# A change to a kernel

A Trainium2 kernel in Tile. Each change is traced through the code before it is run; then its result is given, and at the end why.

## The inputs

From the reference program:

~~~python
D_MODEL = 1024
BATCH = 1
SEQ = 2048
DEPTH = 1
CHUNK = 64
Q_BLOCK = 128
EPS = 1e-6
D_MIX = D_MODEL
M_HEADS = 4
M_WIDTH = D_MIX // 2
M_HEAD_DIM = M_WIDTH // M_HEADS
CONV_WIDTH = 4
A_HEADS = 4
A_WIDTH = D_MIX - M_WIDTH
A_HEAD_DIM = A_WIDTH // A_HEADS
A_QK_DIM = A_HEAD_DIM // 2
IN_SIZES = (2 * M_WIDTH, M_WIDTH, M_WIDTH, M_HEADS, M_HEADS, A_WIDTH, A_WIDTH, A_WIDTH)
IN_COLS = sum(IN_SIZES)
IN_SPLITS = tuple(int(s) for s in np.cumsum(IN_SIZES)[:-1])
N_GROUPS = 4
EXPERTS_PER_GROUP = 8
N_EXPERTS = N_GROUPS * EXPERTS_PER_GROUP
TOP_K = 2
D_EXPERT = D_MODEL // 2
MOE_BLOCK = 256
kernel_name = 'hymba_mlstm_diffattn_hmoe_block'
_drawn_inputs = setup_inputs
def setup_inputs(seed: int = 0) -> dict:
    key = jax.random.key(seed)
    ks = jax.random.split(key, 24)
    nrm = jax.random.normal
    f32 = jnp.float32
    L = DEPTH
    gain = lambda k, n: 1.0 + 0.01 * nrm(k, (L, n), f32)
    return {
        'x': nrm(ks[0], (BATCH, SEQ, D_MODEL), f32),
        'norm1_w': gain(ks[1], D_MODEL),
        'w_in': nrm(ks[2], (L, D_MODEL, IN_COLS), f32) * D_MODEL ** -0.5,
        'b_igate': 0.1 * nrm(ks[3], (L, M_HEADS), f32),
        'b_fgate': jnp.linspace(3.0, 6.0, M_HEADS, dtype=f32)[None, :] + 0.1 * nrm(ks[4], (L, M_HEADS), f32),
        'conv_w': nrm(ks[5], (L, CONV_WIDTH, 2 * M_WIDTH), f32) * CONV_WIDTH ** -0.5,
        'conv_b': 0.01 * nrm(ks[6], (L, 2 * M_WIDTH), f32),
        'm_norm_w': gain(ks[7], M_HEAD_DIM),
        'q_norm_w': gain(ks[8], A_QK_DIM),
        'k_norm_w': gain(ks[9], A_QK_DIM),
        'lambda_q1': 0.1 * nrm(ks[10], (L, A_QK_DIM), f32),
        'lambda_k1': 0.1 * nrm(ks[11], (L, A_QK_DIM), f32),
        'lambda_q2': 0.1 * nrm(ks[12], (L, A_QK_DIM), f32),
        'lambda_k2': 0.1 * nrm(ks[13], (L, A_QK_DIM), f32),
        'a_norm_w': gain(ks[14], A_HEAD_DIM),
        'w_out': nrm(ks[15], (L, D_MIX, D_MODEL), f32) * D_MIX ** -0.5,
        'norm2_w': gain(ks[16], D_MODEL),
        'w_group': nrm(ks[17], (L, D_MODEL, N_GROUPS), f32) * D_MODEL ** -0.5,
        'b_group': 0.01 * nrm(ks[18], (L, N_GROUPS), f32),
        'w_expert': nrm(ks[19], (L, D_MODEL, N_EXPERTS), f32) * D_MODEL ** -0.5,
        'b_expert': 0.01 * nrm(ks[20], (L, N_EXPERTS), f32),
        'w_gate': nrm(ks[21], (L, N_EXPERTS, D_MODEL, D_EXPERT), f32) * D_MODEL ** -0.5,
        'w_up': nrm(ks[22], (L, N_EXPERTS, D_MODEL, D_EXPERT), f32) * D_MODEL ** -0.5,
        'w_down': nrm(ks[23], (L, N_EXPERTS, D_EXPERT, D_MODEL), f32) * D_EXPERT ** -0.5,
    }
def setup_inputs(seed=0):
    import zlib
    import numpy as np
    out = dict(_drawn_inputs(seed))
    spreads = {}
    factors = {'b_igate': 64.0,
     'conv_b': 4.506,
     'm_norm_w': 3.869,
     'q_norm_w': 5.106,
     'k_norm_w': 4.231,
     'lambda_q1': 5.857,
     'a_norm_w': 4.498,
     'norm2_w': 3.208,
     'b_group': 5.835,
     'b_expert': 4.807}
    for name, (base, spread) in spreads.items():
        noise = np.random.default_rng([zlib.crc32(name.encode()), seed]).standard_normal(out[name].shape)
        drawn = base * np.exp(spread * noise) if base else spread * noise
        out[name] = __import__('jax').numpy.asarray(drawn.astype(out[name].dtype))
    for name, factor in factors.items():
        out[name] = (out[name] * factor).astype(out[name].dtype)
    return out
~~~

## The kernel

This version passes the check below. Parts that the changes do not touch are left out, as marked.

~~~python
import math
import concourse.bass as bass
import concourse.tile as tile
from concourse import mybir
from concourse.bass import ds
F32 = mybir.dt.float32
F32R = mybir.dt.float32r
BF16 = mybir.dt.bfloat16
I32 = mybir.dt.int32
U32 = mybir.dt.uint32
AF = mybir.ActivationFunctionType
OP = mybir.AluOpType
AX = mybir.AxisListType
PSUM = bass.MemoryType.PSUM
DRAM = bass.MemoryType.DRAM
S, D = 2048, 1024
P = 128
NB = S // P
DC = D // P
H = 4
HD = 128
NE = 32
# ... lines 23 to 30 left out
SLOTS = 2048
# ... lines 32 to 35 left out
AHEAD = 3
# ... lines 37 to 53 left out
M, Q = P // 2, P // 4
NEG = -1e30
def block_kernel(tc, a, out):
    nc = tc.nc
    V, A, G, T = nc.vector, nc.scalar, nc.gpsimd, nc.tensor
    def split_h(dst, src, scale=1.0):
        return A.activation(dst, src, AF.Copy, scale=scale)
    def split_l(dst, src, h, scale=None):
        if scale is None:
            return V.tensor_tensor(dst, src, h.bitcast(F32), OP.subtract)
        else:
            return V.scalar_tensor_tensor(dst, src, scale, h.bitcast(F32), op0=OP.mult, op1=OP.subtract)
    def rsqrt(pool, src, scale, bias, nm):
        n = src.shape[1]
        z = pool.tile([P, n], F32, name=nm + "z", tag=nm + "z")
        V.tensor_scalar(z, src, scale, bias, op0=OP.mult, op1=OP.add)
        y = pool.tile([P, n], F32, name=nm + "y", tag=nm + "y")
        V.tensor_scalar(y.bitcast(I32), z.bitcast(I32), -0.5, float(0x5F3759DF), op0=OP.mult, op1=OP.add)
        V.tensor_scalar(z, z, -0.5, None, op0=OP.mult)
        t = pool.tile([P, n], F32, name=nm + "t", tag=nm + "t")
        for _ in range(3):
            if n == 1:
                V.tensor_scalar(t, y, z, y, op0=OP.mult, op1=OP.mult)
                V.tensor_scalar(y, t, 1.5, y, op0=OP.add, op1=OP.mult)
            else:
                V.tensor_tensor(t, y, y, OP.mult)
                V.tensor_tensor(t, t, z, OP.mult)
                V.scalar_tensor_tensor(y, t, 1.5, y, op0=OP.add, op1=OP.mult)
        return y
    def mm3(ps, xh, xl, wh, wl, start, stop):
        T.matmul(ps, xh, wh, start=start, stop=False)
        T.matmul(ps, xh, wl, start=False, stop=False)
        T.matmul(ps, xl, wh, start=False, stop=stop)
    def bcast(ap, n):
        return bass.AP(tensor=ap.tensor, offset=ap.offset, ap=[[0, P], [1, n]])
    def cols(ap, n):
        return bass.AP(tensor=ap.tensor, offset=ap.offset, ap=[[1, P], [P, n]])
    x, w_in = a["x"][0], a["w_in"][0]
    with tc.tile_pool(name="const", bufs=1) as cp, tc.tile_pool(name="dram", bufs=1, space=DRAM) as dp:
        hT_d = dp.tile([NB, P, 2, DC, P], F32, name="hT_d")
        q_d = dp.tile([H, 4, 2, 2, 64, 512], F32, name="q_d")
        k_d = dp.tile([H, 4, 2, 2, 64, 512], F32, name="k_d")
        v_d = dp.tile([S, 512], F32, name="v_d")
        cat_d = dp.tile([S, D], F32, name="cat_d")
        vrow_d = dp.tile([H * NB, P], F32, name="vrow_d")
        h2_d = dp.tile([S, D], F32, name="h2_d")
        tb_d = dp.tile([NE * SLOTS, 4], F32, name="tb_d")
        ident = cp.tile([P, P], F32, name="ident")
        before = cp.tile([P, P], BF16, name="before")
        nw = cp.tile([P, 2], F32, name="nw")
        cnt = cp.tile([P, NE], F32, name="cnt")
        cnti = cp.tile([1, 3 * NE + 1], I32, name="cnti")
        ids_at, n_at, n_of, n_max = 0, NE, 2 * NE, 3 * NE
        eid = {}
        keep = tc.tile_pool(name="keep", bufs=1, side="right")
        hs0 = keep.__enter__().tile([P, 2, 2, DC, P], F32R, name="hs0")
        front = tc.tile_pool(name="front", bufs=1, side="right")
        c1 = front.__enter__()
        cmask = c1.tile([P, P], F32, name="cmask")
        with tc.tile_pool(name="iota", bufs=1) as tp:
            jp = tp.tile([P, P], I32, name="jp")
            G.iota(jp, pattern=[[1, P]], base=0, channel_multiplier=-1)
            V.tensor_scalar(ident, jp, 0.0, None, op0=OP.is_equal)
            V.tensor_scalar(before, jp, 0.0, None, op0=OP.is_gt)
            V.tensor_scalar(cmask, jp, 0.0, NEG, op0=OP.is_lt, op1=OP.mult)
        qm = c1.tile([P, P], BF16, name="qm")
        V.memset(qm, 0.0)
        V.memset(qm[0:1, 0:64], NEG)
        km = c1.tile([P, P], BF16, name="km")
        V.memset(km, 0.0)
        V.memset(km[0:1, 64:128], 1.0)
        ones64 = c1.tile([64, P], F32, name="ones64")
        V.memset(ones64, 1.0)
        n1c = c1.tile([P, DC], F32, name="n1c")
        G.dma_start(n1c, cols(a["norm1_w"], DC))
        qw = c1.tile([P, 2], F32, name="qw")
        gb = c1.tile([P, 2, H], F32, name="gb")
        cw = c1.tile([P, 4, 2 * H], F32, name="cw")
        cb = c1.tile([P, 2 * H], F32, name="cb")
        neglam = c1.tile([P, 1], F32, name="neglam")
        for j, nm in enumerate(("q_norm_w", "k_norm_w")):
            for m in range(2):
                G.dma_start(qw[m * 64:(m + 1) * 64, j:j + 1], a[nm].rearrange("l d -> d l"))
        G.dma_start(gb[:, 0, :], bcast(a["b_igate"], H))
        G.dma_start(gb[:, 1, :], bcast(a["b_fgate"], H))
        mark = {}
        def after(later, earlier):
            tc.add_manual_dep(later.ins, earlier.ins.name,
                              mybir.DependencyInfo(mybir.DependencyClass.NoSync, mybir.DependencyReason.DATA),
                              reason="issue order")
        def later(ins):
            after(ins, mark["POOL"])
        def late_constants(lam4):
            for j, nm in enumerate(("m_norm_w", "a_norm_w")):
                later(G.dma_start(nw[:, j:j + 1], a[nm].rearrange("l d -> d l")))
            for j in range(4):
                later(G.dma_start(cw[:, j, :], a["conv_w"][0, j].rearrange("(c p) -> p c", p=P)))
            later(G.dma_start(cb, cols(a["conv_b"], 2 * H)))
            for j, nm in enumerate(("lambda_q1", "lambda_k1", "lambda_q2", "lambda_k2")):
                later(G.dma_start(lam4[:, j, :], bcast(a[nm], 64)))
        def lambdas(lam4):
            after(V.tensor_scalar(nw[:, 1:2], nw[:, 1:2], 1.0 - LAMBDA_INIT, None, op0=OP.mult), mark["DVE"])
            with tc.tile_pool(name="lam", bufs=1) as lp:
                lprod = lp.tile([P, 2, 64], F32, name="lprod")
                after(V.tensor_tensor(lprod, lam4[:, 0:4:2, :], lam4[:, 1:4:2, :], OP.mult), mark["DVE"])
                lsum = lp.tile([P, 2], F32, name="lsum")
                V.tensor_reduce(lsum, lprod, axis=AX.X, op=OP.add)
                A.activation(lsum, lsum, AF.Exp)
                V.scalar_tensor_tensor(neglam, lsum[:, 1:2], -LAMBDA_INIT, lsum[:, 0:1], op0=OP.add, op1=OP.subtract)
        def fill_table():
            with tc.tile_pool(name="fill", bufs=1) as fp:
                ft = fp.tile([P, P, 4], F32, name="ft")
                V.memset(ft, 0.0)
                G.iota(ft[:, :, 0].bitcast(I32), pattern=[[0, P]], base=1 << 20, channel_multiplier=0)
                G.iota(ft[:, :, 2].bitcast(I32), pattern=[[1, P]], base=S, channel_multiplier=0)
                tv = tb_d.rearrange("(p r j) c -> p r j c", p=P, j=P)
                for r in range(NE * SLOTS // P // P):
                    later(G.dma_start(tv[:, r], ft))
                zt = fp.tile([P, 256], F32, name="zt")
                V.memset(zt, 0.0)
                for c in range(4):
                    later(G.dma_start(out[S:OROWS, c * 256:(c + 1) * 256], zt))
# ... lines 176 to 203 left out
        with tc.tile_pool(name="wa", bufs=1) as wap, tc.tile_pool(name="sa", bufs=2) as sx, \
                tc.tile_pool(name="pa", bufs=1, space=PSUM) as pp:
            order = list(range(2, NB)) + [0, 1]
            XB = {}
            def load_x(p):
                XB[p] = sx.tile([P, D], F32, name="xt")
# ... lines 210 to 212 left out
            def norm_block(p):
                xt = XB[p]
                sq = sx.tile([P, D], BF16, name="sq", bufs=1)
                ss = sx.tile([P, 1], F32, name="ss")
                A.activation(sq, xt, AF.Square, accum_out=ss)
                mark["X"] = V.tensor_scalar(xt, xt, rsqrt(sx, ss, 1.0 / D, EPS, "rx"), None, op0=OP.mult)
# ... lines 219 to 234 left out
            with tc.tile_pool(name="wst", bufs=4, reuse_waits="tile") as sp:
                for j, (dst, src, n) in enumerate(pieces):
                    k = 2 if n > 4 else DC
                    for d in range(0, DC, k):
# ... lines 239 to 245 left out
                        if n == 256 and d % 4 == 0:
                            G.tensor_tensor(lo, st, hi.bitcast(F32), OP.subtract)
# ... lines 248 to 253 left out
            for p in range(NB):
# ... lines 255 to 269 left out
                for j in range(2):
                    ps = proj(j * 512, 512, "pq" if j == 0 else "pk")
                    A.activation(sq2[:, j, :], ps, AF.Square)
# ... lines 273 to 281 left out
                for j in range(2):
                    ps = proj(1024 + j * 260, 260, f"pv{j}")
                    A.activation(vt[:, j * 256:(j + 1) * 256], ps[:, :256], AF.Copy)
# ... lines 285 to 300 left out
                if p == 0:
                    one = sp.tile([P, 1], F32, name="one", bufs=1)
                    mark["POOL"] = G.tensor_copy(one, vt[:, :1])
# ... lines 304 to 323 left out
        sp = rr.__enter__()
# ... lines 325 to 338 left out
        def gates_a():
# ... lines 340 to 345 left out
            A.activation(t1, gf, AF.Abs)
            A.activation(t1, t1, AF.Exp, scale=-1.0)
            A.activation(t1, t1, AF.Ln, bias=1.0)
# ... lines 349 to 367 left out
        def gates_c():
# ... lines 369 to 378 left out
            A.activation(ir, vrow, AF.Exp, bias=mprev)
            V.tensor_scalar(em, mt, -1.0, math.log(4.0 * math.sqrt(128.0)), op0=OP.mult, op1=OP.add)
            A.activation(em, em, AF.Exp)
# ... lines 382 to 397 left out
        def load_hs(U):
# ... lines 399 to 402 left out
            for b in range(2):
                G.dma_start(HS[U][:, b], hT_d[2 * u + b])
        def load_qt(U):
# ... lines 406 to 409 left out
            for hl in range(2):
                for o in range(2):
                    G.dma_start(QT[U][hl * 64:(hl + 1) * 64, o],
                                q_d[r, u // 2, hl ^ o, :, :, u % 2 * 256:(u % 2 + 1) * 256].rearrange("m d t -> d m t"))
        def load_kv(B):
# ... lines 415 to 418 left out
            for hl in range(2):
                G.dma_start(KT[B][hl * 64:(hl + 1) * 64], k_d[r, sb, hl].rearrange("m d t -> d m t"))
            VA[B] = sp.tile([P, 4, HD], F32, name="va", bufs=5)
            nc.sync.dma_start(VA[B], v_d[sb * 512:(sb + 1) * 512, r * P:(r + 1) * P].rearrange("(b p) e -> p b e", p=P))
        def qk_atoms(U, j):
            r, u = divmod(U, 8)
            box = {}
            def mms(d0):
# ... lines 427 to 436 left out
                if d0 == DC - 2:
# ... lines 438 to 443 left out
                    A.activation(raw[:, 3:], ps, AF.Copy)
# ... lines 445 to 448 left out
                    A.activation(t, raw[:, 3:], AF.Identity, scale=cw[:, 3, c:c + 1], bias=cb[:, c:c + 1])
# ... lines 450 to 452 left out
                    A.activation(sl, t, AF.Tanh, scale=0.5)
# ... lines 454 to 460 left out
        def vo_atoms(g):
# ... lines 462 to 464 left out
            def mms(d0):
# ... lines 466 to 471 left out
                if d0 == DC - 2:
                    v1 = sp.tile([P, HD + 1], F32, name="v1")
                    G.memset(v1[:, HD:], 1.0)
                    A.activation(v1[:, :HD], ps[:, :HD], AF.Copy)
                    A.activation(unit(U)["tho"][:, b, :], ps[:, HD:], AF.Tanh, scale=0.5)
                    BLK.setdefault(g, {})["v1"] = v1
            return [lambda d0=d0: mms(d0) for d0 in (0, 2, 4, 6)]
        def score_atoms(g):
# ... lines 480 to 482 left out
            B = BLK.setdefault(g, {})
            width = [512 if c < sb else (b + 1) * P for c in range(nch)]
            def score(m, c):
# ... lines 486 to 511 left out
                for c2 in range(nch):
                    n = width[c2]
                    mark["ACT"] = A.activation(B["p", m][:, c2 * 512:c2 * 512 + n], B["sc", m, c2][:, :n], AF.Exp, bias=nm,
                                 scale=0.125, accum_out=B["rs"][:, m, c2:c2 + 1])
            return [lambda m=m, c=c: score(m, c) for m in range(2) for c in range(nch)]
        def combine_atoms(g):
            i = g % NB
            sb, b = divmod(i, 4)
            B = BLK[g]
# ... lines 521 to 529 left out
        def pv_atoms(g):
# ... lines 531 to 533 left out
            B = BLK[g]
            nb = [4 if c < sb else b + 1 for c in range(nch)]
            def turn(c):
# ... lines 537 to 542 left out
                if (c + i) % 2 == 0:
                    A.activation(aT[:, :n], pt[:, :n], AF.Copy)
                else:
                    V.tensor_copy(aT[:, :n], pt[:, :n])
            def pv(c):
# ... lines 548 to 553 left out
                if c == nch - 1:
                    un = unit(g // 2)
                    A.activation(un["ast"][:, g % 2, :], po, AF.Copy, scale=B["rv"][:, 0:1])
                    sqa = sp.tile([P, HD], BF16, name="sqa", bufs=1)
                    A.activation(sqa, un["ast"][:, g % 2, :], AF.Square, accum_out=un["nrm"][:, g % 2:g % 2 + 1])
# ... lines 559 to 562 left out
        def ml_atoms(g):
            r, i = divmod(g, NB)
            hc, U, b = g, g // 2, g % 2
            B = BLK.setdefault(g, {})
# ... lines 567 to 570 left out
            def decay():
                vb = sp.tile([P, P], F32, name="vb", bufs=3)
                nc.sync.dma_start(vb, bass.AP(tensor=vrow_d.tensor, offset=vrow_d.offset + hc * P, ap=[[0, P], [1, P]]))
                G.tensor_tensor(vb, vb, cmask, OP.add)
                A.activation(vb, vb, AF.Exp, bias=ucol[:, hc:hc + 1])
                B["dT"] = vb
            def smat():
# ... lines 578 to 583 left out
                A.activation(B["kw"], ps[:, P:2 * P], AF.Copy, scale=B["dT"][:, P - 1:P])
            def products():
# ... lines 586 to 602 left out
                else:
                    bq = sp.tile([P, w], F32, name="bq")
                    A.activation(bq, ps[:, :w], AF.Copy, scale=icol[:, hc:hc + 1])
                    V.tensor_tensor(num, ps[:, 2 * w:3 * w], bq, OP.add)
            return [decay, smat, products]
        def norms(U):
# ... lines 609 to 619 left out
            G.tensor_tensor(mst, mst, dd.unsqueeze(2).to_broadcast([P, 2, HD]), OP.mult)
            for b in range(2):
                sqa = sp.tile([P, HD], BF16, name="sqa", bufs=1)
                A.activation(sqa, mst[:, b, :], AF.Square, scale=0.5, accum_out=nrm[:, 2 + b:3 + b])
            ry = rsqrt(sp, nrm, 1.0 / HD, EPS, "rn")
            V.tensor_scalar(ry[:, 2:4], ry[:, 2:4], 0.5, None, op0=OP.mult)
            for j, (st, c0) in enumerate(((ast, 512 + r * P), (mst, r * P))):
                G.tensor_tensor(st, st, ry[:, 2 * j:2 * j + 2].unsqueeze(2).to_broadcast([P, 2, HD]), OP.mult)
# ... lines 628 to 659 left out
        def turn_cat(b, hf):
            pt = pp.tile([P, 512], F32, name="w", bufs=3)
            for j in range(4):
                c = b * D + (hf * 4 + j) * P
# ... lines 664 to 672 left out
        def first_sum(b):
            for n in range(2):
                c, x2 = slice(n * 512, (n + 1) * 512), R4[0][:, b * D + n * 512:b * D + (n + 1) * 512]
# ... lines 676 to 734 left out
        def load(slot, j, wg, wu, wd, queue=nc.sync):
# ... lines 736 to 742 left out
        def load_next(t, queue=nc.sync):
# ... lines 744 to 746 left out
            elif i < NE:
                load(t % RAWS, j, *(a[w][0, ds(eid[i], 1)].rearrange("o k n -> (o k) n") for w in ("w_gate", "w_up", "w_down")), queue)
# ... lines 749 to 769 left out
        with tc.tile_pool(name="oo", bufs=2, reuse_waits="tile") as sp, \
                tc.tile_pool(name="po", bufs=1, space=PSUM, reuse_waits="tile") as pp:
            NL = 8 + NE
            CT, XT, CH, RT = {}, {}, {}, {}
            def fetch_block(i):
                rows = slice(i * P, (i + 1) * P)
                CT[i] = sp.tile([P, D], F32, name="ct", bufs=1)
                nc.sync.dma_start(CT[i], cat_d[rows, :])
                XT[i] = sp.tile([P, D], F32, name="xt")
                nc.sync.dma_start(XT[i], x[rows, :])
            def turn_block(i, hf):
                pt = pp.tile([P, 4, P], F32, name="pt", bufs=2)
                for j in range(4):
                    T.transpose(pt[:, j, :], CT[i][:, (hf * 4 + j) * P:(hf * 4 + j + 1) * P], ident)
                ch = hs0[:, i % 2, :, hf * 4:hf * 4 + 4, :]
                split_cat(ch, pt, hf)
                CH[i, hf] = ch
            XT[0], XT[1] = R4[0][:, :D], R4[0][:, D:]
            fetch_block(2)
            n2b = sp.tile([P, D], F32, name="n2b", bufs=1)
            nc.sync.dma_start(n2b, bcast(a["norm2_w"], D))
            n2c = sp.tile([P, DC], F32, name="n2c", bufs=1)
            nc.sync.dma_start(n2c, cols(a["norm2_w"], DC))
            wr = sp.tile([P, DC, NL], F32, name="wr", bufs=1)
            V.memset(wr[:, :, NG:8], 0.0)
            nc.sync.dma_start(wr[:, :, :NG], a["w_group"][0].rearrange("(c p) n -> p c n", p=P))
            nc.sync.dma_start(wr[:, :, 8:], a["w_expert"][0].rearrange("(c p) n -> p c n", p=P))
            rb = sp.tile([P, NL], F32, name="rb", bufs=1)
            V.memset(rb[:, NG:8], -3e38)
            nc.sync.dma_start(rb[:, :NG], bcast(a["b_group"], NG))
            nc.sync.dma_start(rb[:, 8:], bcast(a["b_expert"], NE))
            io32 = sp.tile([P, NE], F32, name="io32", bufs=1)
            G.iota(io32, pattern=[[1, NE]], base=0, channel_multiplier=0, allow_small_or_imprecise_dtypes=True)
            base = sp.tile([P, NE], F32, name="base", bufs=1)
            G.iota(base, pattern=[[SLOTS, NE]], base=0, channel_multiplier=0, allow_small_or_imprecise_dtypes=True)
            m3 = sp.tile([NE, 3, NE], F32, name="m3", bufs=1)
            pcol = sp.tile([NE, 3], F32, name="pcol", bufs=1)
            G.iota(pcol[:, 0:1], pattern=[[0, 1]], base=0, channel_multiplier=1, allow_small_or_imprecise_dtypes=True)
            V.tensor_scalar(pcol[:, 1:2], pcol[:, 0:1], FIXED - 0.5, None, op0=OP.subtract)
            V.tensor_scalar(pcol[:, 2:3], pcol[:, 0:1], float(FIXED), 0.0, op0=OP.subtract, op1=OP.min)
            V.tensor_scalar(pcol[:, 2:3], pcol[:, 2:3], 1e6, None, op0=OP.mult)
            V.scalar_tensor_tensor(pcol[:, 2:3], pcol[:, 0:1], 1.0 / P, pcol[:, 2:3], op0=OP.mult, op1=OP.add)
            V.tensor_scalar(m3[:, 1, :], io32[:NE], FIXED - 0.5, None, op0=OP.is_gt)
            V.scalar_tensor_tensor(m3[:, 0, :], io32[:NE], pcol[:, 0:1], m3[:, 1, :], op0=OP.is_lt, op1=OP.mult)
            V.tensor_copy(m3[:, 2, :], ident[:NE, :NE])
            ones32 = sp.tile([NE, NE], F32, name="ones32", bufs=1)
            V.memset(ones32, 1.0)
            onesb = sp.tile([P, P], BF16, name="onesb", bufs=1)
            V.memset(onesb, 1.0)
            V.memset(cnt, 0.0)
            V.tensor_tensor(wr, wr, n2c.unsqueeze(2).to_broadcast([P, DC, NL]), OP.mult)
            wrs = sp.tile([P, DC, 2, NL], F32R, name="wrs", bufs=1)
            split_h(wrs[:, :, 0, :], wr)
            split_l(wrs[:, :, 1, :], wr, wrs[:, :, 0, :])
            fold = sp.tile([2 * NL, NL], F32, name="fold", bufs=1)
            V.tensor_tensor(fold, ident[:2 * NL, :NL], ident[:2 * NL, NL:2 * NL], OP.add)
            def add_half(i, py, n):
                c = slice(n * 512, (n + 1) * 512)
                V.tensor_tensor(XT[i][:, c], py[n], XT[i][:, c], OP.add)
            def finish_block(i, py):
                x2 = XT[i]
                if i > 1:
                    for n in range(2):
                        add_half(i, py, n)
                nc.sync.dma_start(out[i * P:(i + 1) * P, :], x2)
                R = RT[i] = {"h2": sp.tile([P, D], F32, name="h2", bufs=1), "ss": sp.tile([P, 1], F32, name="ss")}
                A.activation(R["h2"], x2, AF.Square, accum_out=R["ss"])
                R["ry"] = rsqrt(sp, R["ss"], 1.0 / D, EPS, "r2")
            def finish_half(i, py, n):
                c = slice(n * 512, (n + 1) * 512)
                if n == 0:
                    RT[i] = {"h2": sp.tile([P, D], F32, name="h2", bufs=1)}
                R = RT[i]
                add_half(i, py, n)
                R["ss", n] = sp.tile([P, 1], F32, name="ss")
                A.activation(R["h2"][:, c], XT[i][:, c], AF.Square, accum_out=R["ss", n])
                if n:
                    V.tensor_tensor(R["ss", 0], R["ss", 0], R["ss", 1], OP.add)
                    R["ry"] = rsqrt(sp, R["ss", 0], 1.0 / D, EPS, "r2")
                    nc.sync.dma_start(out[i * P:(i + 1) * P, :], XT[i])
            def turn_x2(i, hf):
                R = RT[i]
                pt = pp.tile([P, 4, P], F32, name="pt", bufs=2)
                for j in range(4):
                    T.transpose(pt[:, j, :], XT[i][:, (hf * 4 + j) * P:(hf * 4 + j + 1) * P], ident)
                hT = sp.tile([P, 4, 2, P], F32R, name="hT")
                split_h(hT[:, :, 0, :], pt)
                split_l(hT[:, :, 1, :], pt, hT[:, :, 0, :])
                R["hT", hf] = hT
            def normed(i):
                R = RT[i]
                if i < NB - 1:
                    V.scalar_tensor_tensor(R["h2"], XT[i], R["ry"], n2b, op0=OP.mult, op1=OP.mult)
                else:
                    A.activation(R["h2"], XT[i], AF.Copy, scale=R["ry"])
                    G.tensor_tensor(R["h2"], R["h2"], n2b, OP.mult)
                nc.sync.dma_start(h2_d[i * P:(i + 1) * P, :], R["h2"])
            def logits(i, d0, d1):
# ... lines 868 to 873 left out
                if d1 == DC:
                    R["lt"] = sp.tile([2 * NL, P], F32, name="lt")
                    A.activation(R["lt"], pl[:, :P], AF.Copy)
                    V.tensor_tensor(R["lt"], pl[:, P:], R["lt"], OP.add)
            def route_a(i):
# ... lines 879 to 914 left out
                A.activation(eg, lg[:, 0:NG], AF.Exp, bias=wg[:, 0:1], accum_out=wg[:, 1:2])
                A.activation(wg[:, 3:4], me[:, 1:2], AF.Exp, bias=wg[:, 2:3])
                R.update(wg=wg)
            def route_b(i):
# ... lines 919 to 921 left out
                T.matmul(pr[:, 0, :], before, R["ohb"], start=True, stop=True)
# ... lines 923 to 928 left out
                for k in (0, 2):
                    G.iota(en[:, :, k].bitcast(I32), pattern=[[0, 2]], base=i * P, channel_multiplier=1)
                V.memset(en[:, :, 3], 0.0)
                at = sp.tile([P, NE], F32, name="at")
                V.tensor_tensor(at, pr[:, 0, :], base, OP.add)
                V.tensor_tensor(base, pr[:, 1, :], base, OP.add)
# ... lines 935 to 937 left out
                posi = sp.tile([P, 2], I32, name="posi")
                V.tensor_copy(posi, pos)
                st = [G.indirect_dma_start(out=tb_d, out_offset=bass.IndirectOffsetOnAxis(ap=posi[:, j:j + 1], axis=0),
                                           in_=en[:, j, :], in_offset=None) for j in range(2)]
                tc.declare_no_dep(st[1].ins, st[0].ins, reason="slots of another expert")
                V.tensor_tensor(cnt, pr[:, 1, :], cnt, OP.add)
# ... lines 944 to 996 left out
            V.scalar_tensor_tensor(t3, cnt[:NE, None, :].to_broadcast([NE, 3, NE]), float(HEAVY), m3, op0=OP.is_gt, op1=OP.mult)
            oc = sp.tile([NE, 8], F32, name="oc", bufs=1)
            V.tensor_reduce(oc[:, 0:3], t3, axis=AX.X, op=OP.add)
            taken, total, mine, rest, ka, kb, key, rank = (oc[:, j:j + 1] for j in range(8))
            V.tensor_scalar(rest, total, -1.0, float(NE - FIXED), op0=OP.mult, op1=OP.add)
            V.tensor_scalar(kb, taken, pcol[:, 1:2], total, op0=OP.subtract, op1=OP.mult)
            V.tensor_scalar(ka, taken, LEAD, rest, op0=OP.add, op1=OP.mult)
            V.tensor_scalar(ka, ka, kb, mine, op0=OP.add, op1=OP.mult)
            V.tensor_scalar(key, ka, kb, pcol[:, 2:3], op0=OP.subtract, op1=OP.add)
            o1 = sp.tile([NE, NE], F32, name="o1", bufs=1)
            V.tensor_scalar(o1, ident[:NE, :NE], key, None, op0=OP.mult)
            kr = pp.tile([P, 2, NE], F32, name="prk")
            T.matmul(kr[:NE, 0, :], ones32, o1, start=True, stop=True)
            V.tensor_scalar(o1, kr[:NE, 0, :], key, None, op0=OP.is_lt)
            V.tensor_reduce(rank, o1, axis=AX.X, op=OP.add)
            V.tensor_scalar(o1, io32[:NE], rank, None, op0=OP.is_equal)
            V.tensor_tensor(t3[:, 0, :], cnt[:NE], m3[:, 2, :], OP.mult)
            V.tensor_reduce(ka, t3[:, 0, :], axis=AX.X, op=OP.add)
            kr = pp.tile([P, 2, NE], F32, name="prk")
            T.matmul(kr[:1, 0, :], pcol[:, 0:1], o1, start=True, stop=True)
            T.matmul(kr[:1, 1, :], ka, o1, start=True, stop=True)
            V.tensor_copy(cnti[:, :2 * NE].rearrange("o (k e) -> o k e", k=2), kr[:1])
            mc = sp.tile([1, 1], F32, name="mc")
            V.reduce_max(mc, cnt[0:1, :], axis=AX.X)
            V.tensor_copy(cnti[:, n_of:n_max], cnt[0:1, :])
            V.tensor_copy(cnti[:, n_max:], mc)
        keep.__exit__(None, None, None)
        sched = tc.manual_schedule()
        sched.__enter__()
        with tc.tile_pool(name="mo", bufs=2, reuse_waits="tile") as sp, \
                tc.tile_pool(name="pm", bufs=1, space=PSUM, reuse_waits="tile") as pp:
            R4 += [sp.tile([P, 2048], F32, name=f"R{j}", bufs=1) for j in range(EARLY, RAWS)]
            xg0 = sp.tile([P, D], F32, name="xg0", bufs=1)
            xg1 = sp.tile([P, D], F32, name="xg1", bufs=1)
            yE = sp.tile([P, D], F32, name="yE", bufs=1)
            for t in (xg0, xg1, yE):
                G.memset(t, 0.0)
            IX = {}
            def fetch_slots(i):
                if i < NE:
                    if i < FIXED:
                        eid[i] = i
# ... lines 1039 to 1050 stand in the diff
                                     bounds_check=S - 1, oob_is_err=False)
            def new_xT():
                return sp.tile([P, 2, DC, P], F32R, name="xT")
            def turn(xT, xg, hfs=(0, 1)):
                for hf in hfs:
                    pt = pp.tile([P, 4, P], F32, name="pt", bufs=2)
                    for j in range(4):
                        T.transpose(pt[:, j, :], xg[:, (hf * 4 + j) * P:(hf * 4 + j + 1) * P], ident)
                    h = slice(hf * 4, hf * 4 + 4)
                    split_h(xT[:, 0, h, :], pt)
                    split_l(xT[:, 1, h, :], pt, xT[:, 0, h, :])
            def hidden(pgu, n):
                th = sp.tile([P, n], F32, name=f"th{n}", tag=f"th{n}")
                A.activation(th, pgu[:, :n], AF.Tanh, scale=0.5)
                V.scalar_tensor_tensor(th, th, 1.0, pgu[:, :n], op0=OP.add, op1=OP.mult)
                V.tensor_tensor(th, pgu[:, n:2 * n], th, OP.mult)
                return th
            def new_pgu():
                return [pp.tile([P, 512], F32, name="pgu", bufs=2) for _ in range(2)]
            def new_py():
                return [pp.tile([P, 512], F32, name=f"py{n}", bufs=1) for n in range(2)]
            def new_hT():
                return sp.tile([P, 2, 4, P], F32R, name="hT", bufs=1)
            def ffn1(pgu, xT, d, w):
                wh, wl = (t.rearrange("p (m n) -> p m n", m=2) for t in w)
                for c in range(2):
                    n = slice(c * 256, (c + 1) * 256)
                    for m, (l, r) in enumerate(((0, wh), (0, wl), (1, wh))):
                        T.matmul(pgu[c], xT[:, l, d, :], r[:, :, n], start=d == 0 and m == 0, stop=d == DC - 1 and m == 2)
            def turn_h(th, hT, c):
                pt = pp.tile([P, 4, P], F32, name="pt", bufs=2)
                for j in range(2):
                    T.transpose(pt[:, j, :], th[:, j * P:(j + 1) * P], ident)
                b = slice(c * 2, c * 2 + 2)
                split_h(hT[:, 0, b, :], pt[:, 0:2, :])
                split_l(hT[:, 1, b, :], pt[:, 0:2, :], hT[:, 0, b, :])
            def ffn2(py, hT, f, w):
                wh, wl = w
                for n in range(2):
                    c = slice(n * 512, (n + 1) * 512)
                    for m, (l, r) in enumerate(((0, wh), (0, wl), (1, wh))):
                        T.matmul(py[n], hT[:, l, f, :], r[:, c], start=f == 0 and m == 0, stop=f == 3 and m == 2)
            def emit(py, ix):
                y = sp.tile([P, D], F32, name="y")
                for n in range(2):
                    A.activation(y[:, n * 512:(n + 1) * 512], py[n], AF.Copy, scale=ix[:, 1:2])
                scatter(y, ix)
            def scatter(y, ix):
                G.indirect_dma_start(out=out, out_offset=bass.IndirectOffsetOnAxis(ap=ix[:, 2:3].bitcast(I32), axis=0),
                                     in_=y, in_offset=None, compute_op=OP.add)
            def few_turn_x(m, r0):
                xH = sp.tile([P, DC, M], F32, name="xH", bufs=1)
                for hf in range(2):
                    pt = pp.tile([P, 4, P], F32, name="pt", bufs=2)
                    for j in range(4):
                        T.transpose(pt[:, j, :m], xg1[r0:r0 + m, (hf * 4 + j) * P:(hf * 4 + j + 1) * P],
                                    ident[r0:r0 + m, r0:r0 + m])
                    A.activation(xH[:, hf * 4:hf * 4 + 4, :m], pt[:, :, :m], AF.Copy)
                return xH
            def few_ffn1(xH, e, m, c):
                px = pp.tile([P, 512], F32, name="px", bufs=2)
                for d in range(DC):
                    w = R4[(6 * e + d // 2) % RAWS][:, d % 2 * 1024:(d % 2 + 1) * 1024].rearrange("p (m n) -> p m n", m=2)
                    for q in range(P // m):
                        h = c * 2 + q
                        T.matmul(px[q * m:(q + 1) * m, :2 * P], xH[:, d, :m], w[:, :, h * P:(h + 1) * P],
                                 start=d == 0, stop=d == DC - 1, skip_group_check=True)
                return hidden(px, P)
            def few_turn_h(th, hH, c):
                pt = pp.tile([P, 4, P], F32, name="pt", bufs=2)
                T.transpose(pt[:, 0, :], th, ident)
                A.activation(hH[:, c, :], pt[:, 0, :], AF.Copy)
            def few_ffn2(hH, e, m):
                px = pp.tile([P, 512], F32, name="px", bufs=2)
                n, w = P // m, D * m // P
                for f in range(4):
                    raw = R4[(6 * e + 4 + f // 2) % RAWS][:, f % 2 * 1024:(f % 2 + 1) * 1024]
                    for q in range(n):
# ... lines 1129 to 1150 stand in the diff
                fetch_slots(i)
            gather(IX[0][:, 0], xg1)
            gather(IX[1][:, 0], xg0)
            for u in range(LOOK):
                ready(u)
            xT = new_xT()
            turn(xT, xg1)
            for t in range(EARLY, RAWS):
                load_next(t, nc.scalar)
            py, hT, th, waiting = None, None, None, None
            for e in range(NE + 1):
                u = first_half(e)
                fetch_slots(e + AHEAD)
                if e < NE:
                    n = nc.values_load(cnti[:1, n_at + e:n_at + e + 1], min_val=0, max_val=S, skip_runtime_bounds_check_because=why)
                    gather(IX[e][:, 1], xg1)
                    xTn = new_xT() if e + 1 < NE else None
                    pgu = new_pgu()
                    for d in range(DC):
                        ffn1(pgu, xT, d, parts((u + d) // 2, d % 2))
                        ready(u + d + LOOK)
                        if d < 2 and e:
                            if d == 0:
                                hT = new_hT()
                            turn_h(th[d], hT, d)
                        if d == 2 and waiting:
                            emit(*waiting)
                        if d in (3, 5) and xTn is not None:
                            turn(xTn, xg0, (d // 4,))
                            if d == 5 and e + 2 < NE:
                                gather(IX[e + 2][:, 0], xg0)
                        if d in (3, 5) and e:
                            done(e - 1, 4 + d // 4)
                        if d == 4:
                            tc.mark_branch_hint_location(f"more{e}", n > P, engines)
                    thn = [hidden(p, 256) for p in pgu]
                else:
                    emit(*waiting)
                    hT = new_hT()
                    for d in range(2):
                        turn_h(th[d], hT, d)
                    thn = None
                if e:
                    py = new_py()
                def down(f):
                    if e:
                        v = first_half(e) + (8 if e < NE else 0) + f
                        ffn2(py, hT, f, parts(v // 2, v % 2))
                        ready(v + LOOK)
# ... lines 1200 to 1228 stand in the diff
                    down(2)
                    down(3)
                if e:
                    waiting = (py, IX[e - 1][:, 0])
                if e < NE:
                    xT, th = xTn, thn
            emit(*waiting)
            sched.__exit__(None, None, None)
            n = nc.values_load(cnti[:1, n_max:], min_val=0, max_val=S, skip_runtime_bounds_check_because=why)
            with tc.If(n > 2 * P):
                with tc.For_i(0, NE, 1) as e:
                    ne = nc.values_load(cnti[:1, ds(n_of + e, 1)], min_val=0, max_val=S, skip_runtime_bounds_check_because=why)
                    with tc.If(ne > 2 * P):
                        with tc.For_i(2 * P, ne, P) as s0:
                            ix = sp.tile([P, 4], F32, name="ix")
                            nc.sync.dma_start(ix, tb_d[ds(e * SLOTS + s0, P), :])
                            gather(ix, xg0)
                            w = [a[k][0, ds(e, 1)].rearrange("o k n -> (o k) n") for k in ("w_gate", "w_up", "w_down")]
                            for j in range(6):
                                load(j, j, *w)
                            hT, py, pgu = new_hT(), new_py(), new_pgu()
                            xT = new_xT()
                            turn(xT, xg0)
                            for d in range(DC):
                                split(d // 2, d // 2, d % 2)
                                ffn1(pgu, xT, d, parts(d // 2, d % 2))
                            for c in range(2):
                                turn_h(hidden(pgu[c], 256), hT, c)
                            for f in range(4):
                                split(4 + f // 2, f // 2, f % 2)
                                ffn2(py, hT, f, parts(f // 2, f % 2))
                            emit(py, ix)
        ring_b.__exit__(None, None, None)
        ring_c.__exit__(None, None, None)
        ring_a.__exit__(None, None, None)
_INS = ["x", "norm1_w", "w_in", "b_igate", "b_fgate", "conv_w", "conv_b", "m_norm_w", "q_norm_w", "k_norm_w",
        "lambda_q1", "lambda_k1", "lambda_q2", "lambda_k2", "a_norm_w", "w_out", "norm2_w", "w_group", "b_group",
        "w_expert", "b_expert", "w_gate", "w_up", "w_down"]
def kernel(**inputs):
    import numpy as np
    import concourse.bacc as bacc
# ... lines 1270 to 1276 left out
    out = nc.dram_tensor("out", (OROWS, D), F32, kind="ExternalOutput").ap()
# ... lines 1278 to 1280 left out
    return r.results[0]["out"][:S].reshape(1, S, D)
~~~

## The check

Each version is built for the chip and then run in the instruction-level simulator with its race detector on. The run must end, and the outputs must be finite and agree with the reference within bounds. A version can fail by a data race, a semaphore race, a deadlock, NaN or inf, wrong values, a read of memory that it has not written, or a refusal by the build. The simulator fills memory that was never written with NaN and refuses most reads of bytes that still belong to an earlier tile. Tile gives a tile its slot at its first write; tiles of one tag take their slots in the order in which the code first writes them, while other ready work may be reordered; a deadlock over slots is found when the kernel is built.

## Change 1, to the kernel above

~~~diff
--- before.py
+++ after.py
@@ -1039,12 +1039,9 @@
                     else:
                         eid[i] = nc.values_load(cnti[:1, ids_at + i:ids_at + i + 1], engines=(mybir.EngineType.SP, mybir.EngineType.Activation)[:2 if i < 3 else 1], min_val=0,
                                                 max_val=NE - 1, skip_runtime_bounds_check_because="a place's expert")
-                    IX[i] = sp.tile([P, 5, 4], F32, name="ix2", bufs=AHEAD + 2)
+                    IX[i] = sp.tile([P, 2, 4], F32, name="ix2", bufs=AHEAD + 5)
                     e = eid[i]
-                    nc.sync.dma_start(IX[i][:, :2], tb_d[ds(e * SLOTS, 2 * P), :].rearrange("(k p) c -> p k c", p=P))
-                    for k, m, r0 in ((2, Q, 0), (3, M, 0), (4, M, M)):
-                        for q in range(P // m):
-                            nc.sync.dma_start(IX[i][q * m:(q + 1) * m, k], tb_d[ds(e * SLOTS + P + r0, m), :])
+                    nc.sync.dma_start(IX[i], tb_d[ds(e * SLOTS, 2 * P), :].rearrange("(k p) c -> p k c", p=P))
             def gather(ix, xg):
                 G.indirect_dma_start(out=xg, out_offset=None, in_=h2_d,
                                      in_offset=bass.IndirectOffsetOnAxis(ap=ix[:, 0:1].bitcast(I32), axis=0),
@@ -1129,22 +1126,20 @@
                         T.matmul(px[q * m:(q + 1) * m, :w], hH[:, f // n, f % n * m:(f % n + 1) * m],
                                  raw[:, q * w:(q + 1) * w], start=f == 0, stop=f == 3, skip_group_check=True)
                 return px
-            def few_down(e, m, xH, between=()):
-                between = list(between) + [lambda: None] * 2
-                between[0]()
+            def few_up(e, m, xH):
+                return [few_ffn1(xH, e, m, c) for c in range(m // Q)]
+            def few_down(e, m, th):
                 hH = sp.tile([P, 2, P], F32, name="hH", bufs=1)
-                th = [few_ffn1(xH, e, m, c) for c in range(m // Q)]
-                between[1]()
                 for c, t in enumerate(th):
                     few_turn_h(t, hH, c)
                 return few_ffn2(hH, e, m)
             def few_emit(e, m, r0, px):
-                w, k = D * m // P, 2 if m == Q else 3 + r0 // M
+                w = D * m // P
                 for q in range(P // m):
-                    A.activation(yE[r0:r0 + m, q * w:(q + 1) * w], px[q * m:(q + 1) * m, :w], AF.Copy,
-                                 scale=IX[e][q * m:(q + 1) * m, k, 1:2])
-            def few_return(e, m, r0):
-                scatter(yE[r0:r0 + m], IX[e][:m, 4 if r0 else 1])
+                    A.activation(yE[r0:r0 + m, q * w:(q + 1) * w], px[q * m:(q + 1) * m, :w], AF.Copy)
+                G.tensor_scalar(yE[r0:r0 + m], yE[r0:r0 + m], IX[e][r0:r0 + m, 1, 1:2], None, op0=OP.mult)
+            def few_return(e, m):
+                scatter(yE[:m], IX[e][:m, 1])
             engines = [mybir.EngineType.PE, mybir.EngineType.DVE, mybir.EngineType.Activation, mybir.EngineType.Pool]
             why = "counts of 2048 tokens"
             for i in range(AHEAD):
@@ -1200,29 +1195,36 @@
                 down(0)
                 down(1)
                 if e < NE:
-                    last = (lambda: down(2), lambda: down(3))
                     with tc.If(n > P, label=f"more{e}", preferred_fallthrough_block=True) as more:
                         tc.mark_branch_hint_location(f"more{e}b", n > P + Q, engines)
+                        xH = few_turn_x(Q, 0)
+                        down(2)
+                        ta = few_up(e, Q, xH)
                         with tc.If(n > P + Q, label=f"more{e}b", preferred_fallthrough_block=True) as many:
                             tc.mark_branch_hint_location(f"more{e}c", n > P + M, engines)
-                            px = few_down(e, M, few_turn_x(M, 0), last)
+                            xH = few_turn_x(Q, Q)
+                            pa = few_down(e, Q, ta)
+                            tb = few_up(e, Q, xH)
+                            few_emit(e, Q, 0, pa)
+                            down(3)
+                            pb = few_down(e, Q, tb)
                             with tc.If(n > P + M, label=f"more{e}c", preferred_fallthrough_block=True) as most:
                                 xH = few_turn_x(M, M)
-                                few_emit(e, M, 0, px)
-                                few_return(e, M, 0)
-                                few_emit(e, M, M, few_down(e, M, xH))
-                                few_return(e, M, M)
+                                few_emit(e, Q, Q, pb)
+                                few_emit(e, M, M, few_down(e, M, few_up(e, M, xH)))
+                                few_return(e, P)
                             with most.Else():
-                                few_emit(e, M, 0, px)
-                                few_return(e, M, 0)
+                                few_emit(e, Q, Q, pb)
+                                few_return(e, M)
                         with many.Else():
-                            few_emit(e, Q, 0, few_down(e, Q, few_turn_x(Q, 0), last))
-                            few_return(e, Q, 0)
+                            down(3)
+                            few_emit(e, Q, 0, few_down(e, Q, ta))
+                            few_return(e, Q)
                         for j in range(4):
                             done(e, j)
                     with more.Else():
-                        for f in last:
-                            f()
+                        down(2)
+                        down(3)
                         for j in range(4):
                             done(e, j)
                 else:
~~~

### Trace

1. Hunks, in order.
- Hunk 1: `IX[i]` goes from `[P, 5, 4]` with 5 buffers to `[P, 2, 4]` with `AHEAD + 5` = 8, tag `ix2`. One DMA fills it; the DMAs filling planes 2 to 4 are gone.
- Hunk 2: `few_up` is split out of `few_down`, whose `between` hooks go. `few_emit` copies unscaled on ACT, then scales `yE[r0:r0 + m]` in place on Pool by `IX[e][r0:r0 + m, 1, 1:2]`. `few_return` scatters rows 0 to m in one call. Tags touched: `hH`, `th128`, `px`.
- Hunk 3: the conditional nest now processes 32 rows, 32 more, then 64. `few_turn_x(Q, Q)` is new. `down(2)` moves into `more`, and `down(3)` into both arms of `many`.

2. Does anything still read planes 2 to 4 of `IX`? The printed readers are `gather(IX[..][:, 0 or 1])`, `emit(*waiting)` with `IX[e - 1][:, 0]`, `few_emit` plane 1 and `few_return` plane 1. The old `k = 2 if m == Q else 3 + r0 // M` is removed. The DMA target is `[P, 2, 4]` and the source `"(k p) c -> p k c"` has k = 2, so the whole tile is written.

3. Are eight buffers enough? At trip e, `fetch_slots(e + AHEAD)` allocates e+3 while `waiting` still holds plane 0 of e-2, emitted later at d == 2. Live tiles are e-2 to e+3, which is six. The reused slot is that of e-5, whose last reader was issued in trip e-3 at the latest. Payload is 8 × 32 = 256 bytes against 5 × 80 = 400, so no new space is needed.

4. Is the gate on the right row? Slot P + p lies in partition p of plane 1. Row r0 + i of the second block is in `yE[r0 + i]`, and the multiplier is `IX[e][r0 + i, 1, 1:2]`. For (Q,0), (Q,Q) and (M,M) the ranges are 0-31, 32-63 and 64-127, the same partitions for input, scalar and output. All operands are SBUF fp32, so Pool's lack of PSUM access does not matter. The PSUM read stays on ACT.

5. `few_turn_x(Q, Q)`: `xg1[32:64, ...]` is transposed against `ident[32:64, 32:64]` into `pt[:, j, :32]`. Row tile start is 32 and size 32, a legal position. Could two row tiles write one PSUM bank at once? All four transposes into one `pt` use row tile 32. An earlier tenant of that bank was read by ACT before its slot was released, which separates earlier PE writes. ACT then writes `xH[:, hf * 4:hf * 4 + 4, :32]`, and `few_ffn1` reads `xH[:, d, :32]` for d 0 to 7, all written.

6. Shapes for m = 32. `few_up` runs c = 0 only; q = 0 to 3 gives h = 0 to 3 and writes `px[q*32:(q+1)*32, :256]`, so `hidden(px, P)` finds all 128 partitions filled. `few_down` writes `hH[:, 0, :]`. In `few_ffn2`, n = 4 and f = 0 to 3, so f // 4 = 0, with column blocks f*32; only the written half is read. Output is w = 256 per q. Is `start` per q harmful? The quadrants differ, so each clearing covers its own quadrant. For m = 64, two c values give h = 0 to 3, both halves of `hH` are written, and f // 2 reads both.

7. Slots of `px` (2), on the deepest path:
- ta up: #1, read by `hidden`.
- pa: #2.
- tb up: #3, reusing #1, whose reader was issued before.
- `few_emit(e, Q, 0, pa)` reads #2.
- pb: #4, reusing #2, released by that emit.
- `few_emit(e, Q, Q, pb)` precedes `few_up(e, M, xH)`, so #5 takes the slot of #3 and #6 that of #4.
- Final down: #7 takes that of #5, consumed by its `hidden`.
No allocation needs a reader written after it. The printed banks are `pt` 2, `pgu` 2, `py0`, `py1`, `px` 2, which is eight, as before.

8. Slots of the SBUF tags. `th128` (2): ta, tb, then two for M; ta is read in the pa down and tb in the pb down, both earlier. `xH` (1): the second writer follows the matmuls of ta; the third follows those of tb. `hH` (1): each new writer follows the previous `few_ffn2`. In the `many.Else` arm ta is first consumed there, and it is not overwritten in between.

9. Do the engines form a cycle? PE before pb needs ACT's emit of pa, and ACT needs only pa's matmuls, already issued on PE. Pool's multiply waits for ACT, and its scatter waits for the multiply. The gather into `xg0` was issued at d == 5; the next gather into `xg1` waits for transposes of this trip. No back edge appears.

10. Is Pool work ordered safely? The scatter reads rows that Pool and ACT wrote. The Trainium skill, on the GPSIMD engine, states that consecutive Pool instructions are not a barrier between its cores, so a completion wait is required; Tile tracks `yE` as a dependency and supplies it. The multiply works in place, each core on its own partitions. The next expert's ACT write of `yE` waits for the scatter's read in the same way.

11. Which rows reach `out`? At n = 150: Q path, rows 0-31. At n = 180: 64 rows with `IX[e][:64, 1]`. At n = 230: 128 rows. Filler indices are S + (slot mod 128), distinct inside one scatter, and the filler weight is 0. The DMA page warns that repeated indices in one accumulate lose an addend; real tokens appear once per expert, so none repeats. Unfilled rows of `xg1` hold the memset 0 or an older finite token, so 0 times them is finite. Successive scatters into `out` remain dependent accesses under Tile.

12. Is each `down` run once per path? Through `more`: `down(2)`, then `down(3)` in `many` or in `many.Else`. Through `more.Else`: both. The `py` group ends at f == 3 on every path before the next `emit`. Its interleaving with `px` is harmless, since the banks differ. The bodies of `ready` and `done` are left out; the old code also traced `down` in several branches, but what state `ready` keeps cannot be checked here. All `done(e, j)` for j 0 to 3 still follow the raw-weight reads.

13. `with many.Else()` and `with most.Else()` each directly follow their If. `pb` is defined before `most`, and `ta` before `many`. Every new name has a writer.

14. Weighing: no certain fault appears. The riskiest new access is Pool's in-place scaling of `yE` by `IX[e][r0:r0 + m, 1, 1:2]`, closed by the single DMA filling both planes and the matching partition range. What remains is the unseen `ready`, now called in an outer branch and then an inner one. The forecast is a pass.

Verdict before the run: it passes the check (chance of passing: 83 in 100).

### Result

The version deadlocked.

~~~text
DeadlockException: Deadlock detected!
Tile th128_18535 (needed by I-18499, BassTileConditionalBlock from kernel.py::1211) is waiting for a slot of tag 'th128' (without tag= or offset=, a tile's tag is its name) of pool 'mo' (bufs=2); only 1 of that tag's slots is held (by th128_18385), but this control-flow block can't start until as many are free as its body uses.
If the tiles on a line above must be live at the same time, raise bufs= for their tag or give some of them another tag.
  line 1280, in kernel: with tile.TileContext(nc) as tc:
~~~

## Trying a fix

The message is about tag `th128` of pool `mo`, bufs=2. Line 1211, counted from the third hunk's 1195, is the If `most`; the tile it waits for is `th128_18535`, and `th128_18385` holds one slot. That holder is likely `ta`: `tb` has its last reader in the down for `pb`, but `ta` comes from before the If `many` and is read in both of its arms, so it stays held until that conditional ends. Inside `most`, `few_up(e, M, xH)` builds a list of two, since `m // Q` is 2, and `few_down` turns neither before both exist. One slot held and two needed exceed two. Hoisting `ta` set this off; step 8 took its read in one arm as its release. The repair must let `most` manage with one slot: turn each half before making the next. That keeps the early `ta` and, unlike bufs=3, needs no further 512 bytes per partition.

~~~diff
--- before.py
+++ after.py
@@ -1212,5 +1212,5 @@
                                 xH = few_turn_x(M, M)
                                 few_emit(e, Q, Q, pb)
-                                few_emit(e, M, M, few_down(e, M, few_up(e, M, xH)))
+                                few_emit(e, M, M, few_down(e, M, (few_ffn1(xH, e, M, c) for c in range(M // Q))))
                                 few_return(e, P)
                             with most.Else():
~~~

`few_down` draws each half from the generator and transposes it before the next, so `most` needs one `th128` slot beside `ta`. `hH` is allocated first and filled half by half, and `px` needs one slot beside the held `pb`, as the old `most` did beside its `px`. No storage is added. The risk is that blocks count tiles rather than their peak, though the old `px` use speaks against it, or that the left-out `ready` hides another fault. A pass is likely. Chance of passing: 82 in 100.

The patched version deadlocked.

~~~text
DeadlockException: Deadlock detected!
Tile th128_18536 (needed by I-18499, BassTileConditionalBlock from kernel.py::1211) is waiting for a slot of tag 'th128' (without tag= or offset=, a tile's tag is its name) of pool 'mo' (bufs=2); only 1 of that tag's slots is held (by th128_18385), but this control-flow block can't start until as many are free as its body uses.
If the tiles on a line above must be live at the same time, raise bufs= for their tag or give some of them another tag.
  line 1280, in kernel: with tile.TileContext(nc) as tc:
~~~

### A second try, on top of the first

The first try named the right tag and block, but its patch fell short. Line 1211 is still blocked with `th128_18385` holding one slot; only the waiting tile's number moved, by one, as `hH` is now created earlier. Turning the halves one by one did not lower what `most` demands: it has two `th128` tiles, and both slots must still be free. Counted back from I-18499, the holder is `ta`, made before `many` and read in `many` and `many.Else`, so it is held throughout `most`. One held plus two demanded exceeds two. The repair can take `ta` out of `th128`. Tag `y` has two slots of `[P, D]`, is used only by `emit`, and no printed line inside `more` takes one, so `ta` can live there without the 512 bytes that a third `th128` slot would add.

~~~diff
--- before.py
+++ after.py
@@ -1057,6 +1057,6 @@
                     split_h(xT[:, 0, h, :], pt)
                     split_l(xT[:, 1, h, :], pt, xT[:, 0, h, :])
-            def hidden(pgu, n):
-                th = sp.tile([P, n], F32, name=f"th{n}", tag=f"th{n}")
+            def hidden(pgu, n, tag=None):
+                th = sp.tile([P, n], F32, name=f"th{n}", tag=tag or f"th{n}")
                 A.activation(th, pgu[:, :n], AF.Tanh, scale=0.5)
                 V.scalar_tensor_tensor(th, th, 1.0, pgu[:, :n], op0=OP.add, op1=OP.mult)
@@ -1105,5 +1105,5 @@
                     A.activation(xH[:, hf * 4:hf * 4 + 4, :m], pt[:, :, :m], AF.Copy)
                 return xH
-            def few_ffn1(xH, e, m, c):
+            def few_ffn1(xH, e, m, c, tag=None):
                 px = pp.tile([P, 512], F32, name="px", bufs=2)
                 for d in range(DC):
@@ -1113,5 +1113,5 @@
                         T.matmul(px[q * m:(q + 1) * m, :2 * P], xH[:, d, :m], w[:, :, h * P:(h + 1) * P],
                                  start=d == 0, stop=d == DC - 1, skip_group_check=True)
-                return hidden(px, P)
+                return hidden(px, P, tag)
             def few_turn_h(th, hH, c):
                 pt = pp.tile([P, 4, P], F32, name="pt", bufs=2)
@@ -1200,5 +1200,5 @@
                         xH = few_turn_x(Q, 0)
                         down(2)
-                        ta = few_up(e, Q, xH)
+                        ta = [few_ffn1(xH, e, Q, 0, "y")]
                         with tc.If(n > P + Q, label=f"more{e}b", preferred_fallthrough_block=True) as many:
                             tc.mark_branch_hint_location(f"more{e}c", n > P + M, engines)
~~~

With `ta` in `y`, no `th128` slot is held when `most` starts, since `tb` was read before `pb`. `more` needs one `y` slot; the tile of this trip's `emit` has its scatter issued at d == 2, and the second slot exists anyway. A slot is sized to its largest tile, so storage does not grow. The remaining risk is `pb`, held in `px` across `most`, but the old kernel held a `px` tile there too. A pass is likely. Chance of passing: 83 in 100.

The patched version passed the check.

The run confirms that moving `ta` into tag `y` cures the fault for the check; the patched version was not run on a chip. It gives up slot freedom: `ta` and the `y` tiles of `emit` now share two slots. The first forecast's "`most` needs one `th128` slot beside `ta`" is false by the second message. The generator stayed in the patch.

## Why change 1 failed

The rule comes from the message: a block "can't start until as many are free as its body uses". Here `ta`, made before `many` and read in both of its arms, was still held when `most` had to start, so `most` waited for a slot that only the end of `many`, the block enclosing it, gives back. The message names the holder only by number; the last patch took only `ta` out of the tag and passed, which shows that it was `ta`.

The second run sharpens the rule. Reading the first half before the second was made still left the block waiting, so here one free slot that could be used in turn was not enough.

Before the change `few_down` made and consumed `th` itself, so no `th128` tile was live across a nested If.

On a chip. The build stops while the instructions are being ordered, so no program exists and nothing reaches a chip.

The trace in hindsight. Step 8 went wrong: "ta is read in the pa down and tb in the pb down, both earlier". It rotated slots along one path as if the code were straight-line. It noted that the `many.Else` arm also reads `ta`, without asking when the slot is then released, nor how many slots the nested block demands before it starts.

Step 7 reasons the same way: "#6 that of #4" is doubtful, because `pb` is read in both arms of `most` and may be held until `most` ends. The patched version kept `pb` there and passed, as did the old kernel with its own `px` tile read in both arms of `most`. So the runs do not show by which slots `px` is served, nor that a tile counts against the very block whose arms read it.

Step 9's "No back edge appears" looked at data order and left out slot waits at control-flow blocks. Step 14's "no certain fault appears" falls with step 8: the fault lay in the slots of `th128`, not in the scaling of `yE` that it called the riskiest access.

To carry over. When a change moves a tile's allocation outside an If whose arms read it, count it as held throughout that If. Add the slots of the same tag that a nested block uses which does not itself read that tile, as `most` does not read `ta`; these are never more than `bufs` however many tiles it makes. Compare the sum with `bufs`; do not count on such a block's tiles taking turns in the slots that are left.
